# A change to a kernel

A Trainium2 kernel in raw Bass. Each change is traced through the code before it is run; then its result is given, and at the end why.

## The inputs

From the reference program:

~~~python
D_MODEL = 1024
BATCH = 1
SEQ = 512
DEPTH = 1
HEAD_DIM = 64
N_HEADS_A = 8
N_KV_A = 2
N_HEADS_B = 8
N_KV_B = 2
WIDTH_A = N_HEADS_A * HEAD_DIM
WIDTH_B = N_HEADS_B * HEAD_DIM
MIX_WIDTH = WIDTH_A + WIDTH_B
Q_BLOCK = 128
WINDOW = 128
GRID_W = 64
ROPE_THETA = 10000.0
EPS = 1e-6
D_FF = ((8 * D_MODEL + 3 * 256 - 1) // (3 * 256)) * 256
IN_COLS = (N_HEADS_A + 2 * N_KV_A + N_HEADS_B + 2 * N_KV_B) * HEAD_DIM
SPLITS = tuple(int(s) for s in np.cumsum([WIDTH_A, N_KV_A * HEAD_DIM, N_KV_A * HEAD_DIM,
                                           WIDTH_B, N_KV_B * HEAD_DIM])[:])
CHUNK = 64
MIX_WIDTH_2 = D_MODEL
ATTN_WIDTH = MIX_WIDTH_2 // 2
N_HEADS = 8
HEAD_DIM_2 = ATTN_WIDTH // N_HEADS
POOL_WIDTH = MIX_WIDTH_2 - ATTN_WIDTH
POOL_WINDOWS = (2, 4, 8, 16)
N_POOL_GROUPS = len(POOL_WINDOWS)
POOL_GROUP = POOL_WIDTH // N_POOL_GROUPS
IN_WIDTH = 3 * ATTN_WIDTH + N_HEADS + POOL_WIDTH
D_FF_2 = -(-(8 * D_MODEL) // (3 * 256)) * 256
def setup_inputs(seed=0):
    out = dict(first_inputs(seed))
    for name, value in second_inputs(seed + 1).items():
        if name != "x":
            out[name + "_2"] = value
    return out
def setup_inputs(seed=0):
    import zlib
    import numpy as np
    out = dict(_drawn_inputs(seed))
    spreads = {}
    factors = {'sink_b': 8.0}
    for name, (base, spread) in spreads.items():
        noise = np.random.default_rng([zlib.crc32(name.encode()), seed]).standard_normal(out[name].shape)
        drawn = base * np.exp(spread * noise) if base else spread * noise
        out[name] = __import__('jax').numpy.asarray(drawn.astype(out[name].dtype))
    for name, factor in factors.items():
        out[name] = (out[name] * factor).astype(out[name].dtype)
    return out
~~~

## The kernel

This version passes the check below. Parts that the changes do not touch are left out, as marked.

~~~python
import concourse.bass as bass
from concourse import mybir
from contextlib import ExitStack
F32 = mybir.dt.float32
F32R = mybir.dt.float32r
ALU = mybir.AluOpType
ACT = mybir.ActivationFunctionType
AX = mybir.AxisListType
D, S, NT, KD = 1024, 512, 4, 8
HD = 64
FC = 22
EPS = 1e-6
NEG = -1e30
SBUF0 = 16512
O_XN, O_GR, O_ID, O_IDR, O_SM = 0, 16384, 24576, 25088, 25600
O_RAW, RAW_N, RAW_B = 27648, 3, 4160
O_SPL, SPL_N, SPL_B = O_RAW + RAW_N * RAW_B, 4, 8320
O_H = O_SPL + SPL_N * SPL_B
O_Z = O_H + 32768
Z_B = 212832 - O_Z
C_GMIX, C_GN, C_PS, C_SINK, C_BF, C_SEL, C_M, C_QG, C_KG, C_N = 0, 8, 16, 20, 28, 36, 44, 52, 116, 184
class Sem:
    def __init__(self, name, handle):
        self.name, self.handle, self.n = name, handle, 0
class Queue:
    def __init__(self):
        self.items, self.seen, self.sem = [], {}, None
    def wait(self, *after):
        for t in after:
            if t is None:
                continue
            if isinstance(t, list):
                self.wait(*t)
                continue
            sem, n = t
            if self.seen.get(sem.name, 0) < n:
                self.seen[sem.name] = n
                self.items.append((None, sem.handle, n))
    def __call__(self, fn, *after):
        self.wait(*after)
        self.sem.n += 1
        self.items.append((fn, self.sem.handle, 1))
        return (self.sem, self.sem.n)
    def quiet(self, fn, *after):
        self.wait(*after)
        self.items.append((fn, None, 0))
    def dma(self, out, in_, sem, *after):
        self.wait(*after)
        sem.n += 16
        self.items.append((lambda e: e.dma_start(out, in_), sem.handle, 16))
        return (sem, sem.n)
    def last(self):
        return (self.sem, self.sem.n) if self.sem.n else None
    def run(self, eng):
        for fn, sem, n in self.items:
            if fn is None:
                eng.wait_ge(sem, n)
            elif sem is None:
                fn(eng)
            else:
                fn(eng).then_inc(sem, n)
class Slots:
    def __init__(self, slots):
        self.free = [(s, []) for s in slots]
    def take(self):
        return self.free.pop(0)
    def give(self, slot, *tokens):
        self.free.append((slot, list(tokens)))
def build_kernel(nc, a, out, stop=None, dump=None):
    ctx = ExitStack()
    def at(name, shape, dtype, off):
        return nc.alloc_sbuf_tensor_at(name, shape, dtype, offset=SBUF0 + off)
    def sem(name):
        return Sem(name, ctx.enter_context(nc.semaphore(name)))
    with ctx:
        sp, pe, dve, act, pool = Queue(), Queue(), Queue(), Queue(), Queue()
        queues = dict(pe=pe, dve=dve, act=act, pool=pool)
        def phase(name):
            for k, q in queues.items():
                q.sem = sem(f"{k}_{name}")
        marks = {}
        def now():
            return [q.last() for q in queues.values()]
        XN = at("XN", [128, NT, D], F32, O_XN)
        GR = at("GR", [128, 2, D], F32, O_GR)
        IDF = at("IDF", [128, 128], F32, O_ID)
        IDR = at("IDR", [128, 128], F32R, O_IDR)
        SMC = at("SMC", [128, C_N], F32, O_SM)
        WRK = at("WRK", [128, 512 - C_N], F32, O_SM + 4 * C_N)
        RAW = at("RAW", [128, RAW_N, RAW_B // 4], F32, O_RAW)
        SPL = at("SPL", [128, SPL_N, 2, SPL_B // 8], F32R, O_SPL)
        HT = at("HT", [128, KD, 2, S], F32R, O_H)
        def z(name, shape, dtype, off):
            n = 4
            for s in shape[1:]:
                n *= s
            assert off % 32 == 0 and off + n <= Z_B, (name, off, n, Z_B)
            return at(name, shape, dtype, O_Z + off)
        PS = ctx.enter_context(nc.psum_tensor("PS", [128, 8 * 512], F32))
        def bank(b, n=512, o=0):
            return PS[:, b * 512 + o:b * 512 + o + n]
        banks = Slots(range(8))
        wcol = [0]
        def work(n):
            c = wcol[0]
            wcol[0] += n
            assert wcol[0] <= 512 - C_N, wcol
            return WRK[:, c:c + n]
        def f(x):
            return x.bitcast(F32)
        def mm(out_, lhsT, rhs, start, stop):
            return lambda e: e.matmul(out_, lhsT, rhs, start=start, stop=stop, skip_group_check=True)
        def mm3(out_, l, r, start, stop, after=(), signal=False):
            (lh, ll), (rh, rl) = l, r
            pe.quiet(mm(out_, lh, rh, start, False), *after)
            pe.quiet(mm(out_, lh, rl, False, False))
            last = mm(out_, ll, rh, False, stop)
            return pe(last) if signal else pe.quiet(last)
        def a_copy(o, i, *after, scale=None):
            if scale is None:
                return act(lambda e: e.activation(o, i, ACT.Copy), *after)
            return act(lambda e: e.activation(o, i, ACT.Copy, scale=scale), *after)
        def a_fn(o, i, func, *after, **kw):
            return act(lambda e: e.activation(o, i, func, **kw), *after)
        def tt(q, o, x, y, op, *after):
            return q(lambda e: e.tensor_tensor(o, x, y, op), *after)
        def ts(q, o, x, s1, s2, op0, op1, *after):
            if s2 is None:
                return q(lambda e: e.tensor_scalar(o, x, s1, None, op0), *after)
            return q(lambda e: e.tensor_scalar(o, x, s1, s2, op0, op1), *after)
        def stt(o, x, s, y, op0, op1, *after):
            return dve(lambda e: e.scalar_tensor_tensor(o, x, s, y, op0, op1), *after)
        def copy(q, o, i, *after):
            return q(lambda e: e.tensor_copy(o, i), *after)
        def zero(q, o, *after):
            return q(lambda e: e.memset(o.bitcast(F32), 0.0), *after)
        o_sem = [sem(f"out{i}") for i in range(2 * NT)]
        def finish(loc=None):
            if loc is not None:
                for n, (name, ap) in enumerate(dump.items()):
                    sp.dma(out[name], ap(loc), o_sem[n], now())
            for s in o_sem:
                sp.wait((s, s.n))
            with nc.Block() as block:
                block.sync(sp.run)
                block.tensor(pe.run)
                block.vector(dve.run)
                block.scalar(act.run)
                block.gpsimd(pool.run)
        class Slot:
            def __init__(self, hi, lo, free=None):
                self.hi, self.lo, self.free, self.busy = hi, lo, free, False
        ring = [Slot(SPL[:, n, 0, :], SPL[:, n, 1, :]) for n in range(SPL_N)]
        units, turn_of = [], [0]
        def plan(src, n, slots=None):
            first = len(units)
            for i in range(src.shape[0]):
                if slots is None:
                    slot = ring[turn_of[0] % SPL_N]
                    turn_of[0] += 1
                else:
                    slot = slots[i]
                units.append((src[i], n, slot))
            return first
# ... lines 165 to 167 left out
        def w_load():
            i = wstate["load"]
            if i >= len(units):
                return
            wstate["load"] += 1
            src, n, _ = units[i]
            r = i % RAW_N
            loaded[i] = sp.dma(RAW[:, r, 0:n], src, raw_sem[r], raw_free[r])
# ... lines 176 to 191 left out
        def w_pieces(n_parts=4):
            u = {}
            def hi_():
                i = wstate["split"]
                assert i < len(units) and not units[i][2].busy and not wstate.get("open")
                wstate["split"], wstate["open"] = i + 1, True
                _, n, slot = units[i]
                slot.busy = True
                raw = RAW[:, i % RAW_N, 0:n]
                u.update(i=i, n=n, slot=slot, raw=raw, t=[a_copy(slot.hi[:, 0:n], raw, loaded[i], slot.free)])
            def lo_(p):
                w = u["n"] // n_parts
                c, slot = slice(p * w, (p + 1) * w), u["slot"]
                u["t"].append(tt(pool, slot.lo[:, c], u["raw"][:, c], f(slot.hi[:, c]), ALU.subtract,
                                 loaded[u["i"]], u["t"][0], slot.free))
                if p == n_parts - 1:
                    raw_free[u["i"] % RAW_N] = ready[u["i"]] = u["t"]
                    wstate["open"] = False
                    w_load()
            return [hi_] + [lambda p=p: lo_(p) for p in range(n_parts)]
        def w_get(i):
            while wstate["split"] <= i:
                assert w_split(), (i, wstate)
            return (units[i][2].hi, units[i][2].lo), ready[i]
        def w_done(i, tok, pump=True):
            units[i][2].busy, units[i][2].free = False, tok
            if pump:
                w_split()
        Z_QB, Z_KA, Z_KB, Z_VA, Z_VB, Z_QA = 0, 16384, 24576, 32768, 43008, 53248
        Z_PT, Z_P, Z_MSK, Z_SQ = 69632, 94208, 102400, 103936
        Z_XD, Z_ED = 8192, 40960
        XO = [z(f"XO{n}", [128, 2, 1024], F32R, o) for n, o in enumerate((Z_QA, Z_QA + 8192, Z_KA, Z_VA))]
        XD = [z(f"XD{n}", [128, 2, 1024], F32R, Z_XD + 8192 * n) for n in range(4)]
# ... lines 225 to 227 left out
        U_IN = plan(a["w1a"], 512)
        plan(a["w1"], 1024)
        U_OUT = plan(a["wo1"][0:4], 1024)
        plan(a["wo1"][4:8], 1024, xo)
        U_GU = plan(a["wgu1"], 1024)
        def plan_down(w):
            first = plan(w[0:14], 1024)
            plan(w[14:18], 1024, xd)
            plan(w[18:22], 1024)
            return first
        U_DN = plan_down(a["wd1"])
        U_FU = plan(a["wfu"], 1040)
        U_V = plan(a["wv"], 1024)
        U_QK = plan(a["wqk"], 1024)
        U_BAND = plan(a["band"], 1024)
        U_WP = plan(a["wpool"], 512)
# ... lines 244 to 246 left out
        def cut(pair, o, n):
            return pair[0][:, o:o + n], pair[1][:, o:o + n]
        def ht(k, o, n):
            return HT[:, k, 0, o:o + n], HT[:, k, 1, o:o + n]
        phase("p1")
        XT = z("XT", [128, KD, S], F32, Z_PT)
# ... lines 253 to 257 left out
        def load_xt(n, ks):
            t = sp.dma(XT[:, ks, :], a["xT"][:, ks, :], xt_sem[n])
            for k in range(ks.start, ks.stop):
                t_xt[k] = t
# ... lines 262 to 269 left out
        QA = z("QA", [128, 8, S], F32R, Z_QA)
        QB = z("QB", [128, 8, S], F32R, Z_QB)
        QBf = z("QBf", [128, 8, S], F32, Z_QB)
        KA = z("KA", [128, 2, 2, S], F32R, Z_KA)
        KB = z("KB", [128, 2, 2, S], F32R, Z_KB)
        VA = z("VA", [128, NT, 2, 320], F32R, Z_VA)
        VB = z("VB", [128, NT, 2, 320], F32R, Z_VB)
        MSK = z("MSK", [128, 384], F32, Z_MSK)
        SQ = z("SQ", [128, S], F32, Z_SQ)
        TABA = z("TABA", [128, 2, NT, HD], F32, 86016)
        TG = z("TG", [128, 4, NT, HD], F32, 88064)
        TMP = [z("TMP0", [128, 3, S], F32, 92160), z("TMP1", [128, 3, S], F32, Z_PT),
               z("TMP2", [128, 3, S], F32, Z_PT + 6144)]
        ST = [z("ST0", [128, 8, 128], F32R, 98304), z("ST1", [128, 8, 128], F32R, Z_PT + 12288)]
        STB = at("STB", [128, 8, 128], F32R, O_H + 6 * 4096)
        TABB = at("TABB", [128, 2, NT, HD], F32, O_GR + 4096)
        TB2 = at("TB2", [128, S], F32, O_GR + 6144)
        JUNK = GR[:, 0, :]
        MH = work(8)
        ONE = work(2)
# ... lines 290 to 292 left out
        def rsqrt(o, x, n, *after):
            return tt(pool, o, x, MH[:, 0:n], ALU.pow, t_mh, *after)
# ... lines 295 to 354 left out
        for _, after in tmp.free[1:] + stage.free[1:]:
# ... lines 356 to 387 left out
        def tile(i):
            return slice(i * 128, (i + 1) * 128)
        t_va, t_ka, t_vb, t_kb, t_qa, t_qb = ([None] * NT for _ in range(6))
        b1 = [banks.take() for _ in range(NT)]
        t_c1 = [None] * NT
        for k, part in enumerate(project(U_IN, (1, 1, 2, 2, 2), 512, [bank(b) for b, _ in b1],
                                         [fr for _, fr in b1], t_c1)):
# ... lines 395 to 398 left out
        def kv_norm():
# ... lines 400 to 402 left out
            T, KR = TMP[s], TMP[s2][:, 0:2, :].rearrange("p a (i n) -> p (a i) n", n=256)
# ... lines 404 to 417 left out
            def rope(x, t_x, tab, t_tab_, dst, cs):
                t1 = tt(pool, v2(per[1]), v2(x), cs[0].unsqueeze(2).to_broadcast([128, NT, 2, HD]), ALU.mult, t_x,
                        t_tab_)
                t2 = [tt(dve, v2(per[2])[:, :, :, o:o + 32], v2(x)[:, :, :, 32 - o:64 - o],
                         cs[1][:, :, o:o + 32].unsqueeze(2).to_broadcast([128, NT, 2, 32]), ALU.mult, t_x, t_tab_)
                      for o in (0, 32)]
                return tt(dve, dst, per[1], per[2], ALU.add, t1, t2)
# ... lines 425 to 430 left out
        def kv(i, t_read):
            b = b1[i][0]
            rxi = rx[:, i:i + 1]
            tv = []
            for V, o, zt in ((VA, 128, t_zv[0]), (VB, 384, t_zv[1])):
                dst = V[:, i, 0, 64:320].rearrange("p (h c) -> p h c", c=128)[:, :, 0:HD]
                tv.append(a_copy(dst, heads(bank(b, 128, o)), t_read, zt, t_rx, scale=rxi))
            for V, o, th, out_ in ((VA, 128, tv[0], t_va), (VB, 384, tv[1], t_vb)):
                dst = lambda hl: V[:, i, hl, 64:320].rearrange("p (h c) -> p h c", c=128)[:, :, 0:HD]
                tl = stt(dst(1), heads(bank(b, 128, o)), rxi, f(dst(0)), ALU.mult, ALU.subtract, tv)
                out_[i] = [th, tl]
            banks.give(b, tl)
        def kv_round(i):
            st, t_S = stage.take()
            twice = heads(kv_part["KR"][:, i, :]).unsqueeze(2).to_broadcast([128, 4, 2, HD])
            dst = lambda hl: ST[st][:, :, :].rearrange("p (h s) (c d) -> p h s c d", s=2, d=HD)[:, :, hl, :, :]
            th = a_copy(dst(0), twice, kv_part["r"], t_S)
            tl = tt(dve, dst(1), twice, f(dst(0)), ALU.subtract, th, t_S)
            if i == NT - 1:
                tmp.give(kv_part["s2"], th, tl)
            kv_part[i] = (st, [th, tl])
        def kv_turn(i):
            st, t_s = kv_part[i]
            t, (t_ka[i], t_kb[i]) = turn_halves(ST[st], t_s, [KA[:, :, :, tile(i)].rearrange("p h s t -> p (h s) t"),
                                                              KB[:, :, :, tile(i)].rearrange("p h s t -> p (h s) t")],
                                                (act, act))
            stage.give(st, t)
# ... lines 458 to 484 left out
        def round_heads(R, dst, t_r, t_S):
            th = a_copy(dst[:, :, 0:HD], R, t_r, t_S)
            return [th, tt(dve, dst[:, :, HD:128], R, f(dst[:, :, 0:HD]), ALU.subtract, th, t_S)]
        def q_a_norm(i):
            s, t_T = tmp.take()
            ss, r = work(8), work(8)
            t = a_fn(TMP[s][:, 1, :], bank(b2[i][0]), ACT.Square, t_c2[i], t_T)
            t = dve(lambda e: e.tensor_reduce(ss, heads(TMP[s][:, 1, :]), AX.X, ALU.add), t)
            t = ts(dve, ss, ss, ex64[:, i:i + 1], None, ALU.add, None, t, t_ex64)
            qa_part[i] = (s, r, rsqrt(r, ss, 8, t))
        def q_a_rope(i):
            s, r, t_r8 = qa_part[i]
            QN, T1, T2 = (TMP[s][:, n, :] for n in range(3))
            t_qn = tt(dve, heads(QN), heads(bank(b2[i][0])), r.unsqueeze(2).to_broadcast([128, 8, HD]), ALU.mult, t_r8)
            banks.give(b2[i][0], t_qn)
            cg = TG[:, 0, i, :].unsqueeze(1).to_broadcast([128, 8, HD])
            sg = TG[:, 1, i, :].rearrange("p (t d) -> p t d", t=2).unsqueeze(1).to_broadcast([128, 8, 2, 32])
            t1 = tt(pool, heads(T1), heads(QN), cg, ALU.mult, t_qn, t_tg)
            t2 = tt(dve, halves(T2), halves(QN)[:, :, ::-1, :], sg, ALU.mult, t_qn, t_tg)
            qa_part[i] = (s, [t1, t2])
        def q_a_round(i):
            s, t12 = qa_part[i]
            st, t_S = stage.take()
            t_r = tt(dve, TMP[s][:, 0, :], TMP[s][:, 1, :], TMP[s][:, 2, :], ALU.add, t12)
            t = round_heads(heads(TMP[s][:, 0, :]), ST[st], t_r, t_S)
            tmp.give(s, t)
            qa_part[i] = (st, t)
        def q_a_turn(i):
            st, t_s = qa_part[i]
            t, t_qa[i] = turn_halves(ST[st], t_s, [QA[:, 0:4, tile(i)], QA[:, 4:8, tile(i)]], (act, dve))
            stage.give(st, t)
        def q_b_raw():
            for i in range(NT):
                t_qb[i] = a_copy(QBf[:, 0:4, tile(i)], bank(b3[i][0]).rearrange("p (c d) -> p c d", d=128),
                                 t_c3[i], t_rx8, scale=rx8[:, i:i + 1])
                banks.give(b3[i][0], t_qb[i])
# ... lines 521 to 547 left out
        t_nsink = ts(dve, nsink, SMC[:, C_SINK:C_SINK + 8], -1.0, None, ALU.mult, None, t_smc)
        LAG = 3
        def zero_blocks(places, keys, *after):
            out_ = []
            for h in (0, 1):
                ks = [set(keys(2 * h)), set(keys(2 * h + 1))]
                js = sorted(ks[0] | ks[1])
                for q in (0, 1):
                    for j in js:
                        if j not in ks[q]:
                            out_ += [zero(pool, x[:, :, j - js[0], q * 128:(q + 1) * 128], *after) for x in places[h]]
            return out_
        def attend(unit, P, fill):
            n_units = len(unit)
            st = [dict() for _ in unit]
            ot = {}
            def span(kind, h):
                ks = [j for i in (2 * h, 2 * h + 1) for j in kind["keys"](i)]
                return min(ks), max(ks) + 1
            def step_scores(u):
                kind, p, h, e, i = unit[u]
                mask, sink = kind.get("mask"), kind.get("sink")
                d = st[u]
                n = 128 * len(kind["keys"](i))
                b, free = banks.take()
                t_s = kind["scores"](p, e, i, bank(b, n), free)
                (cols, cfree), (ps, pfree) = ring5.take(), p_slots.take()
                nm, den, rd = (cols[:, c:c + 1] for c in range(3))
                pt = P[:, ps, 0:n]
                if sink is not None:
                    t_sk = copy(pool, P[:, ps, n:n + 1], sink(2 * p + e), pfree, t_nsink)
                if mask is None:
                    t_m = dve(lambda e_: e_.tensor_reduce(nm, bank(b, n), AX.X, ALU.max, negate=True), t_s, cfree)
                    src = bank(b, n)
                else:
                    m, t_mask = mask(i)
                    init = 3e38 if sink is None else nsink[:, 2 * p + e:2 * p + e + 1]
                    t_m = dve(lambda e_: e_.tensor_tensor_reduce(pt, bank(b, n), m, -1.0, init, ALU.add, ALU.min, nm),
                              t_s, cfree, pfree, t_mask, t_nsink)
                    banks.give(b, t_m)
                    src = pt
                if sink is not None:
                    src, t_m = P[:, ps, 0:n + 1], [t_m, t_sk]
                d.update(cols=cols, ps=ps, pt=pt, n=n, src=src, t_m=t_m, nm=nm, den=den, rd=rd, pfree=pfree, b=b)
            def step_exp(u):
                kind, p, h, e, i = unit[u]
                d = st[u]
                nm, den, src = d["nm"], d["den"], d["src"]
                if kind.get("mask") is None:
                    d["e"] = a_fn(d["pt"], src, ACT.Exp, d["t_m"], d["pfree"], bias=nm, accum_out=den)
                    banks.give(d["b"], d["e"])
                else:
                    d["e"] = a_fn(src, src, ACT.Exp, d["t_m"], bias=nm, scale=-1.0, accum_out=den)
            def step_norm(u):
                d = st[u]
                pt, den, rd = d["pt"], d["den"], d["rd"]
                t_r = dve(lambda e_: e_.reciprocal(rd, den), d["e"])
                d["p"] = pool(lambda e_: e_.tensor_scalar(pt, pt, rd, 1.0, ALU.mult, ALU.mult), t_r, d["e"])
                ring5.give(d["cols"], d["p"])
            def step_turn(u):
                kind, p, h, e, i = unit[u]
                d = st[u]
                ks = kind["keys"](i)
                j0, j1 = span(kind, h)
                if i % 2 == 0:
                    d["pt_slot"] = kind["pt"][h].take()
                else:
                    d["pt_slot"] = st[u - 1]["pt_slot"]
                PT, free = d["pt_slot"]
                b, bfree = banks.take()
                for c in range(len(ks)):
                    fn = (lambda c: lambda e_: e_.transpose(bank(b, 128, c * 128), d["pt"][:, c * 128:(c + 1) * 128],
                                                            IDF[:, :]))(c)
                    if c == len(ks) - 1:
                        t = pe(fn, d["p"], bfree, t_idf)
                    else:
                        pe.quiet(fn, d["p"], bfree, t_idf)
                p_slots.give(d["ps"], t)
                q = (i % 2) * 128
                dst = lambda hl: PT[:, hl, ks[0] - j0:ks[-1] + 1 - j0, q:q + 128]
                blocks = bank(b, d["n"]).rearrange("p (c d) -> p c d", d=128)
                th = a_copy(dst(0), blocks, t, free)
                tl = tt(dve, dst(1), blocks, f(dst(0)), ALU.subtract, th, free)
                banks.give(b, tl)
                d["t"] = [th, tl]
            def step_pv(u, part):
                kind, p, h, e, i = unit[u]
                j0, j1 = span(kind, h)
                PT = st[u]["pt_slot"][0]
                js = list(range(j0, j1))
                cut_ = (len(js) + 1) // 2
                mine = js[:cut_] if part == 0 else js[cut_:]
                if h == 0 and e == 0 and part == 0:
                    ot[0] = banks.take()
                ob, free = ot[0]
                for j in mine:
                    first = h == 0 and e == 0 and j == j0
                    last = j == j1 - 1
                    t = mm3(bank(ob, 256, h * 256), kind["values"](p, e, j),
                            (PT[:, 0, j - j0, :], PT[:, 1, j - j0, :]), first, last and h == 1 and e == 1,
                            after=[free, st[u]["t"], st[u - 1]["t"], kind["t_v"]], signal=last)
                if part == 1:
                    kind["pt"][h].give(PT, t, st[u]["pt_slot"][1])
                    if h == 1 and e == 1:
                        banks.give(ob, *kind["done"](p, bank(ob), t))
            for n in range(n_units + LAG + 3):
                if n < n_units:
                    step_scores(n)
                if 0 <= n - 1 < n_units:
                    step_norm(n - 1)
                for fn in fill.get(n, ()):
                    fn()
                if 0 <= n - LAG < n_units:
                    step_turn(n - LAG)
                if n < n_units:
                    step_exp(n)
                for lag, part in ((LAG + 1, 0), (LAG + 2, 1)):
                    u = n - lag
                    if 0 <= u < n_units and unit[u][4] % 2 == 1:
                        step_pv(u, part)
        def pairs(kind):
            return [(kind, p, h, e, i) for p in range(4) for h in (0, 1) for e in (0, 1) for i in (2 * h, 2 * h + 1)]
        def mt(k):
            return HT[:, k, 0, :], HT[:, k, 1, :]
        t_mt = [None] * 8
        SQSA = at("SQSA", [128, S], F32, O_GR)
        SQSB = z("SQSB", [128, S], F32, Z_VA + 8192)
        def group_norm_chunk(k0, sqs, sq_state, t_free):
            def done(p, ob, t):
                k = k0 + p
                g = SMC[:, C_GN + k:C_GN + k + 1]
                hi, lo = mt(k)
                th = a_copy(hi, ob, t, t_free, scale=g)
                t_sq = a_fn(sqs if p == 0 else SQ[:, :], ob, ACT.Square, t, sq_state["free"], sq_state.get("sq"))
                tl = stt(lo, ob, g, f(hi), ALU.mult, ALU.subtract, th, t_sq, t_free)
                if p == 0:
                    sq_state["t"] = t_sq
                else:
                    sq_state["t"] = sq_state["sq"] = tt(pool, sqs, sqs, SQ[:, :], ALU.add, t_sq, sq_state["t"])
                t_mt[k] = [th, tl]
                return t_sq, tl
            return done
        def group_rstd(r, sqs, sq_state):
            b, free = banks.take()
            for i in range(NT):
                t = pe(mm(bank(b, 1, i), sqs[:, tile(i)], ONE[:, 0:1], i == 0, i == NT - 1), sq_state["t"], free, t_one)
            t = ts(dve, r, bank(b, 4), 1.0 / 512, EPS, ALU.mult, ALU.add, t)
            banks.give(b, t)
            return rsqrt(r, r, 4, t)
        def qk_scores(Q, K, keys, t_q, t_k):
            def scores(p, e, i, o, free):
                ks = keys(i)
                kk = slice(ks[0] * 128, ks[-1] * 128 + 128)
                q = Q[:, 2 * p + e, tile(i)]
                pe.quiet(mm(o, q, K[:, p // 2, 0, kk], True, False), free, t_q[i], [t_k[j] for j in ks])
                return pe(mm(o, q, K[:, p // 2, 1, kk], False, True))
            return scores
        t_tb2, rope_t = [None], {}
        def rope_piece(i, n):
            v = lambda x: x.rearrange("p c (h d) -> p c h d", d=HD)
            tb = TB2[:, :].rearrange("p (c d) -> p c d", c=4)
            if n < 4:
                c = slice(2 * (n % 2), 2 * (n % 2) + 2)
                src, dst = QBf[:, c, tile(i)], QBf[:, 4 + c.start:4 + c.stop, tile(i)]
            if n < 2:
                co = TABB[:, 0, i, :].unsqueeze(1).unsqueeze(1).to_broadcast([128, 2, 2, HD])
                rope_t[i, n] = tt(pool, v(dst), v(src), co, ALU.mult, t_qb[i], t_tabb)
            elif n < 4:
                c2 = slice(0, 4)
                x, y = ((0, 32), (32, 0))[n - 2]
                si = TABB[:, 1, i, x:x + 32].unsqueeze(1).unsqueeze(1).to_broadcast([128, 4, 2, 32])
                rope_t[i, n] = tt(pool, v(tb)[:, :, :, x:x + 32], v(QBf[:, c2, tile(i)])[:, :, :, y:y + 32], si,
                                  ALU.mult, t_qb[i], t_tb2[0], t_tabb)
            else:
                c = slice(2 * (n - 4), 2 * (n - 4) + 2)
                dst = QBf[:, 4 + c.start:4 + c.stop, tile(i)]
                rope_t[i, n] = tt(pool, dst, dst, tb[:, c, :], ALU.add, [rope_t[i, m] for m in range(4)])
                if n == 5:
                    t_tb2[0] = [rope_t[i, 4], rope_t[i, 5]]
        stb = [None]
        def q_b_round(i):
            R = QBf[:, 4:8, tile(i)].rearrange("p c (h d) -> p c h d", d=HD)
            dst = lambda o: STB[:, :, o:o + HD].rearrange("p (c h) d -> p c h d", h=2)
            th = a_copy(dst(0), R, t_tb2[0], stb[0], t_ht_free)
            stb[0] = [th, tt(dve, dst(HD), R, f(dst(0)), ALU.subtract, th)]
        def q_b_turn(i):
            t, t_qb[i] = turn_halves(STB, stb[0], [QB[:, 0:4, tile(i)], QB[:, 4:8, tile(i)]], (act, act))
            stb[0] = [stb[0], t]
        PTA = [z(f"PTA{n}", [128, 2, NT, 256], F32R, Z_PT + 8192 * n) for n in range(3)]
        PTB = [z(f"PTB{n}", [128, 2, 3, 256], F32R, Z_PT + 6144 * n) for n in range(4)]
        P = z("P", [128, 4, S], F32, Z_P)
        q_a_turn(3)
        pt_a = Slots(PTA)
        for sl in pt_a.free + p_slots.free:
            sl[1].append(now())
        t_msk = sp.dma(MSK[:, :], a["mask"][:, 0:384], c_sem[4])
        t_ht_free = []
        sqa, sqb = dict(free=[]), dict(free=[])
        def start_b():
            parts3[7]()
            w_split()
            q_b_raw()
            t_ht_free.append(pe.last())
            sqa["free"].append(now())
        va = lambda V: (lambda p, e, j: tuple(V[:, j, hl, 64 + 128 * (p // 2) - 64 * e:192 + 128 * (p // 2) - 64 * e]
                                              for hl in (0, 1)))
        keys_a = lambda i: range(NT)
        keys_b = lambda i: range(max(0, i - 1), min(NT - 1, i + 1) + 1)
        pt_b = [Slots(PTB[2:4]), Slots(PTB[0:2])]
        def zeros(kind_pt, keys, h):
            places = [[], []]
            places[h] = [x for x, _ in kind_pt[h].free]
            t = [now(), zero_blocks(places, keys, now())]
            for _, after in kind_pt[h].free:
                after.append(t)
        kind_a = dict(pt=[pt_a, pt_a], keys=keys_a, scores=qk_scores(QA, KA, keys_a, t_qa, t_ka), values=va(VA), t_v=t_va,
                      done=group_norm_chunk(0, SQSA[:, :], sqa, t_ht_free))
        kind_b = dict(pt=pt_b, keys=keys_b, scores=qk_scores(QB, KB, keys_b, t_qb, t_kb), values=va(VB), t_v=t_vb,
                      mask=lambda i: (MSK[:, 128:384] if i == 0 else MSK[:, 0:256] if i == 3 else MSK[:, 0:384], t_msk),
                      sink=lambda h: nsink[:, h:h + 1],
                      done=group_norm_chunk(4, SQSB[:, :], sqb, t_ht_free))
        ra, rb = work(4), work(4)
        t_r = {}
        def stats_a():
            t_r["a"] = group_rstd(ra, SQSA[:, :], sqa)
            for n in range(2):
                t_gr[n] = sp.dma(GR[:, n, :], a["gain"][n].to_broadcast([128, D]), g_sem[n], now())
            sqb["free"].append(pe.last())
            sqb["sq"] = sqa["sq"]
            for slot in xo:
                slot.busy, slot.free = False, pe.last()
        bo = [[None, None] for _ in range(NT)]
        t_o = {}
        def out_part(i, part, ks):
            bo[i][part] = [banks.take() for _ in range(2)]
            for c in range(2):
                for n, (u, k) in enumerate(ks):
                    t_o[i, part, c] = out_unit(i, part, c, u, k, n == 0, n == len(ks) - 1, n == len(ks) - 1)
        def out_unit(i, part, c, u, k, first, last, signal):
            pair, t_w = w_get(u)
            m = mt(k)
            b, free = bo[i][part][c]
            return mm3(bank(b), (m[0][:, tile(i)], m[1][:, tile(i)]), cut(pair, c * 512, 512), first, last,
                       after=[free if first else None, t_w, t_mt[k]], signal=signal)
        def out_3(part, ks):
            i = NT - 1
            if bo[i][part] is None:
                bo[i][part] = [banks.take() for _ in range(2)]
            for u, k in ks:
                for c in range(2):
                    t = t_o[i, part, c] = out_unit(i, part, c, u, k, k % 4 == 0, k % 4 == 3, True)
                w_done(u, t, pump=False)
        half_a = [(U_OUT + k, k) for k in range(4)]
        half_b = [(U_OUT + k, k) for k in range(4, 8)]
        t_gr = [None, None]
        fill = {}
        def put(n, fn):
            fill.setdefault(n, []).append(fn)
        put(0, parts3[6])
        put(1, start_b)
        for i in range(NT):
            for n in range(6):
                put(2 + 7 * i + n, lambda i=i, n=n: rope_piece(i, n))
            put(9 + 7 * i, lambda i=i: q_b_round(i))
            put(11 + 7 * i, lambda i=i: q_b_turn(i))
        put(32 + LAG + 3, stats_a)
        at_step = 34 + LAG + 3
        for n in range(4):
            for fn in w_pieces():
                put(at_step, fn)
                at_step += 1
        put(64 + LAG + 1, lambda: out_part(0, 0, half_a))
        put(32 + LAG, lambda: zeros(pt_b, keys_b, 0))
        put(32 + LAG + 2, lambda: zeros(pt_b, keys_b, 1))
        attend(pairs(kind_a) + pairs(kind_b), P, fill)
        t_attn = now()
        if stop == "attnB":
            return finish(locals())
        HALF = (slice(0, 512), slice(512, 1024))
        ecols = Slots([work(3) for _ in range(6)])
        def row_rstd(srcs, junk, *after):
            cols, cf = ecols.take()
            sq = [a_fn(junk[:, HALF[c]], src, ACT.Square, t, cf, *after, scale=1.0 / 32, accum_out=cols[:, c:c + 1])
                  for c, (src, t) in enumerate(srcs)]
            t = ts(dve, cols[:, 0:1], cols[:, 0:1], cols[:, 1:2], EPS, ALU.add, ALU.add, *sq)
            return cols, sq, rsqrt(cols[:, 2:3], cols[:, 0:1], 1, t)
        def add_normed(i, srcs, gain, t_gain, E, gap, *after):
            cols, sq, t_r_ = row_rstd(srcs, E[:, 1, :], *after)
            gap()
            read, t_xi = [], []
            for c, (src, t) in enumerate(srcs):
                read.append(stt(E[:, 0, HALF[c]], src, cols[:, 2:3], gain[:, HALF[c]], ALU.mult, ALU.mult,
                                t_r_, sq, t, t_gain, *after))
                t_xi.append(tt(pool if c and i < NT - 1 else dve, XN[:, i, HALF[c]], XN[:, i, HALF[c]], E[:, 0, HALF[c]], ALU.add,
                               read[-1]))
            ecols.give(cols, read)
            return read, t_xi
        def normed(i, t_xi, gain, t_gain, E, gap, *after):
            cols, sq, t_r_ = row_rstd([(XN[:, i, HALF[c]], t_xi[c]) for c in range(2)], E[:, 1, :], *after)
            gap()
            t = [stt(E[:, 1, h], XN[:, i, h], cols[:, 2:3], gain[:, h], ALU.mult, ALU.mult, t_r_, sq, t_gain, *after)
                 for h in HALF]
            ecols.give(cols, t)
            return t
        t_h = [None] * NT
        hbuf = {}
        def turn_h(E, slots):
            def turn_(i):
                s, t_n = hbuf.pop(i)
                toks = []
                for half in range(2):
                    t, t2 = turn(lambda c, half=half: E[:, s, 1, half * 512 + c * 128:half * 512 + (c + 1) * 128],
                                 t_n[half], 4, lambda hl: HT[:, 4 * half:4 * half + 4, hl, tile(i)])
                    toks.append(t2)
                slots.give(s, t)
                t_h[i] = toks
            return turn_
        def no_gap():
            pass
        def both(gaps):
            def run():
                gaps[0]()
                gaps[1]()
            return run
# ... lines 872 to 879 left out
            def gap():
                turn_(1)
                w_split()
# ... lines 883 to 889 left out
        def ffn(u0, G, SG, GP, t_low, t_high, turn_):
            sg, gp = Slots([0, 1]), Slots([0, 1])
            t_g = []
            def products(u, b, free, c0, n, first, last, done, mid=None):
                pair, t_w = w_get(u)
                for k in range(KD):
                    if k == 5 and mid:
                        mid()
                    t = mm3(bank(b, n, c0), cut(pair, k * 128, 128), ht(k, c0, n), first and k == 0, last and k == 7,
                            after=[free, t_w, t_h[c0 // 128:(c0 + n) // 128]], signal=k == 7)
                if done:
                    w_done(u, t)
                return t
# ... lines 903 to 931 left out
            def products(i, c, u, k, first, last, signal):
                pair, t_w = w_get(u)
                b, free = bs[i][c]
                return mm3(bank(b), (G[:, k, 0, tile(i)], G[:, k, 1, tile(i)]), cut(pair, c * 512, 512), first, last,
                           after=[free if first else None, t_w, t_g[k]], signal=signal)
# ... lines 937 to 948 left out
            def m(i):
                for c in range(2):
                    for k in range(14, FC):
                        toks[i, c] = products(i, c, u0 + k, k, False, k == FC - 1, k == FC - 1)
            def m3(ks):
                for k in ks:
                    for c in range(2):
                        t = toks[3, c] = products(3, c, u0 + k, k, False, k == 17, True)
                    w_done(u0 + k, t, pump=False)
            return bs, toks, m, [lambda ks=ks: m3(ks) for ks in ((18, 19), (20, 21), (14, 15), (16, 17))]
        phase("o1")
        E = z("E", [128, 2, 2, D], F32, Z_PT)
# ... lines 961 to 976 left out
        def m_o1(i):
            if i > 0:
                out_part(i, 0, half_a)
            out_part(i, 1, half_b)
            if i == 0:
                t_r["b"] = group_rstd(rb, SQSB[:, :], sqb)
# ... lines 983 to 989 left out
        G = z("G", [128, FC, 2, S], F32R, 8192)
        SG = z("SG", [128, 2, S], F32, 0)
        GP = z("GP", [128, 2, S], F32, 4096)
# ... lines 993 to 1001 left out
        E = z("E2", [128, 2, 2, D], F32, Z_ED)
        e_slots = Slots([0, 1])
        def chain_d1(i, gaps):
            s, free = e_slots.take()
            srcs = [(bank(bs[i][c][0]), t_dn[i, c]) for c in range(2)]
            read, t_xi = add_normed(i, srcs, GR[:, 0, :], t_gr[0], E[:, s, :, :], gaps[0], free, t_dead)
            for c in range(2):
                banks.give(bs[i][c][0], read[c])
            hbuf[i] = (s, normed(i, t_xi, GR[:, 1, :], t_gr[1], E[:, s, :, :], gaps[1]))
# ... lines 1011 to 1023 left out
        YH = z("YH", [128, 2, S], F32R, Z_YH)
        MSK2 = z("MSK2", [128, S], F32, Z_MK2)
        U = z("U", [128, 2, NT, S], F32R, Z_R + 16384)
        Z_L = Z_R + 32768
        LT = z("LT", [128, 4, 32], F32, Z_L)
        ZF = z("ZF", [128, 6, 32], F32, Z_L + 512)
        TRI = z("TRI", [128, S], F32, Z_L + 1280)
        CR = z("CR", [128, S], F32, Z_L + 3328)
# ... lines 1032 to 1062 left out
        t_c = [sp.dma(TRI[:, :], a["tri"], c_sem[1], t_down), sp.dma(MSK2[:, :], a["mask2"], c_sem[4], t_down)]
# ... lines 1064 to 1078 left out
        t_v = [None] * NT
        for k, part in enumerate(project(U_V, (2, 2, 2, 2), 512, [bank(b) for b, _ in bv],
                                         [fr for _, fr in bv], t_v)):
# ... lines 1082 to 1092 left out
        TL = z("TL", [128, 2, S], F32, 0)
        CH = z("CH", [128, S], F32R, Z_L + 3328)
# ... lines 1095 to 1099 left out
        hi, lo, w2 = CH[rows, :], TL[rows, 0, :], TL[rows, 1, :]
        th = a_copy(hi, crow, t, t_down)
        tl = tt(dve, lo, crow, f(hi), ALU.subtract, th, t_down)
# ... lines 1103 to 1125 left out
        P = z("P2", [128, 4, S], F32, Z_R)
        PTC = [[z(f"PTC{n}", [128, 2, 2, 256], F32R, Z_R + 8192 + 4096 * n) for n in range(2)],
               [z(f"PTC{n}", [128, 2, NT, 256], F32R, Z_R + 8192 * n) for n in (2, 3)]]
        pt_c = [Slots(x) for x in PTC]
        for sl in p_slots.free:
            sl[1].append(now())
        t_pl, t_xp = [None] * 4, [[None, None] for _ in range(NT)]
# ... lines 1133 to 1151 left out
        def pool_mix(g):
# ... lines 1153 to 1155 left out
            col = SMC[:, C_PS + g:C_PS + g + 1]
            hi, lo = mt(4 + g)
            th = a_copy(hi, bank(b), t, t_ht_free, scale=col)
            tl = stt(lo, bank(b), col, f(hi), ALU.mult, ALU.subtract, th, t_ht_free)
            banks.give(b, tl)
            t_mt[4 + g] = [th, tl]
            t_pl[g] = t
            if g == 3:
                w_done(U_WP, t, pump=False)
        def out_pool(g):
            i, c = g // 2, g % 2
            b, free = banks.take()
            for k in range(4):
                pair, t_w = w_get(U_OUT2 + k)
                m = mt(4 + k)
                t = mm3(bank(b), (m[0][:, tile(i)], m[1][:, tile(i)]), cut(pair, c * 512, 512), k == 0, k == 3,
                        after=[free, t_w, t_mt[4 + k]], signal=k == 3 or g == 7)
                if g == 7:
                    w_done(U_OUT2 + k, t, pump=False)
            t_xp[i][c] = tt(dve, XN[:, i, HALF[c]], XN[:, i, HALF[c]], bank(b), ALU.add, t)
            banks.give(b, t_xp[i][c])
        t_yh = [None, None]
        def pick(h, *after):
            o, y = YH[rows, h % 2, :], f(Y2[rows, :])
            t_yh[h % 2] = ts(pool, o, y, SMC[rows, C_SEL + h:C_SEL + h + 1], 1.0, ALU.mult, ALU.mult, t_xy, t_x0,
                             *after)
        keys_c = lambda i: range(i + 1)
        def scores_c(p, e, i, o, free):
            n = 128 * (i + 1)
            r = slice(64 * e, 64 * e + 64)
            mm3(o, (Q2[r, p, 0, tile(i)], Q2[r, p, 1, tile(i)]), (K2[r, p, 0, 0:n], K2[r, p, 1, 0:n]), True, False,
                after=[free, t_q2[p], t_k2[p]])
            t = pe(mm(o, X2[:, tile(i)], YH[:, e, 0:n], False, True), t_yh[e])
            if i == NT - 1 and p < 3:
                pick(2 * p + 2 + e, t)
            return t
        def pair_c(p, ob, t):
            hi, lo = mt(p)
            th = a_copy(hi, ob, t, t_pl)
            tl = tt(dve, lo, ob, f(hi), ALU.subtract, th, t_pl)
            t_mt[p] = [th, tl]
            return [tl]
        pick(0)
        pick(1)
        for n in range(2):
            t_gr[n] = sp.dma(GR[:, n, :], a["gain"][4 + n].to_broadcast([128, D]), g_sem[n], t_down)
        zeros(pt_c, keys_c, 0)
        kind_c = dict(pt=pt_c, keys=keys_c, scores=scores_c, mask=lambda i: (MSK2[:, S - 128 * (i + 1):], t_c[1]),
                      values=lambda p, e, j: tuple(V2[:, j, hl, p, 64 * e:64 * e + 128] for hl in (0, 1)),
                      t_v=[t_v2, t_x0], done=pair_c)
        fill = {}
        put(0, lambda: band(0))
        put(1, lambda: band(1))
        put(1, lambda: band(2))
        put(2, lambda: band(3))
        for g in range(4):
            put(3 + g, lambda g=g: pool_mix(g))
        for g in range(8):
            put(8 + 2 * g, lambda g=g: out_pool(g))
        for at_step in (4, 5, 6):
            put(at_step, w_split)
        at_step = 23
        for n in range(4):
            put(at_step, w_split)
            at_step += 3
        put(4, lambda: zeros(pt_c, keys_c, 1))
        attend(pairs(kind_c), P, fill)
        t_attn = now()
        if stop == "attn2":
            return finish(locals())
        phase("o2")
        E = z("E3", [128, 2, 2, D], F32, Z_R)
# ... lines 1228 to 1230 left out
        def m_o2(i, ks=range(4), by_unit=False):
            for c, k in ([(c, k) for k in ks for c in range(2)] if by_unit else [(c, k) for c in range(2) for k in ks]):
                u = U_OUT2 + 4 + k
                pair, t_w = w_get(u)
                m = mt(k)
                b, free = bs[i][c]
                t = t_o2[i, c] = mm3(bank(b), (m[0][:, tile(i)], m[1][:, tile(i)]), cut(pair, c * 512, 512), k == 0,
                                     k == 3, after=[free if k == 0 else None, t_w, t_mt[k]],
                                     signal=k == 3 or by_unit)
                if by_unit and c == 1:
                    w_done(u, t, pump=False)
        def add_plain(i, t, bs_i):
            outs = []
            for c, h in enumerate(HALF):
                outs.append(tt(dve, XN[:, i, h], XN[:, i, h], bank(bs_i[c][0]), ALU.add, t[i, c], t_xp[i][c]))
                banks.give(bs_i[c][0], outs[-1])
            return outs
        def chain_o2(i, gaps):
            s, free = e_slots.take()
            t_xi = add_plain(i, t_o2, bs[i])
            hbuf[i] = (s, normed(i, t_xi, GR[:, 0, :], t_gr[0], E[:, s, :, :], both(gaps), free, t_attn))
# ... lines 1252 to 1262 left out
        E = z("E4", [128, 2, 2, D], F32, Z_ED)
        e_slots = Slots([0, 1])
        def chain_d2(i, gaps):
            s, free = e_slots.take()
            t_xi = add_plain(i, t_dn, bs[i])
            t_n = normed(i, t_xi, GR[:, 1, :], t_gr[1], E[:, s, :, :], both(gaps), free, t_dead)
            e_slots.give(s, [sp.dma(out[0, tile(i), h], E[:, s, 1, h], o_sem[2 * i + c], t_n[c])
                             for c, h in enumerate(HALF)])
# ... lines 1271 to 1276 left out
    def kmajor(w, per):
        k, n = w.shape
        return w.reshape(k // (128 * per), per, 128, n).transpose(0, 2, 1, 3).reshape(-1, 128, per * n)
    def colmajor(w):
        return w.reshape(8, 128, -1, 128).transpose(2, 1, 0, 3).reshape(-1, 128, 1024)
    def gate_up(g, u):
        return c(np.stack([colmajor(g), colmajor(u)], axis=1).reshape(-1, 128, 1024))
# ... lines 1284 to 1338 left out
    def table(ang):
        ang = ang.astype(np.float32).astype(np.float64)
        co, si = np.cos(ang), np.sin(ang)
        both = np.stack([np.concatenate([co, co], axis=1), np.concatenate([-si, si], axis=1)])
        return c(both.reshape(2, 4, 128, 64).transpose(2, 0, 1, 3).astype(np.float32))
# ... lines 1344 to 1346 left out
    before, after = np.where(j >= i, 0.0, NEG), np.where(j <= i, 0.0, NEG)
# ... lines 1348 to 1351 left out
def kernel(**inputs):
    import concourse.bacc as _bacc
    from concourse import mybir as _mybir
    from concourse.bass_utils import run_bass_kernel_spmd as _run
    nc = _bacc.Bacc("TRN2", target_bir_lowering=False, num_devices=1)
    arrays = {f"in_{name}": v for name, v in pack(inputs).items()}
    aps = {name[3:]: nc.dram_tensor(name, v.shape, _mybir.dt.from_np(v.dtype), kind="ExternalInput").ap()
           for name, v in arrays.items()}
    out = nc.dram_tensor("out_0", (1, S, D), F32, kind="ExternalOutput").ap()
    build_kernel(nc, aps, out)
    r = _run(nc, [arrays], core_ids=[0])
    return r.results[0]["out_0"]
~~~

## The check

Each version is built for the chip and then run in the instruction-level simulator with its race detector on. The run must end, and the outputs must be finite and agree with the reference within bounds. A version can fail by a data race, a semaphore race, a deadlock, NaN or inf, wrong values, a read of memory that it has not written, or a refusal by the build. The simulator fills memory that was never written with NaN and refuses most reads of bytes that still belong to an earlier tile.

## Change 1, to the kernel above

~~~diff
--- before.py
+++ after.py
@@ -560,7 +560,7 @@
         def attend(unit, P, fill):
             n_units = len(unit)
             st = [dict() for _ in unit]
-            ot = {}
+            ot, later = {}, []
             def span(kind, h):
                 ks = [j for i in (2 * h, 2 * h + 1) for j in kind["keys"](i)]
                 return min(ks), max(ks) + 1
@@ -649,8 +649,8 @@
                 if part == 1:
                     kind["pt"][h].give(PT, t, st[u]["pt_slot"][1])
                     if h == 1 and e == 1:
-                        banks.give(ob, *kind["done"](p, bank(ob), t))
-            for n in range(n_units + LAG + 3):
+                        later.extend(kind["done"](p, ob, t))
+            for n in range(n_units + LAG + 4):
                 if n < n_units:
                     step_scores(n)
                 if 0 <= n - 1 < n_units:
@@ -661,10 +661,14 @@
                     step_turn(n - LAG)
                 if n < n_units:
                     step_exp(n)
-                for lag, part in ((LAG + 1, 0), (LAG + 2, 1)):
-                    u = n - lag
-                    if 0 <= u < n_units and unit[u][4] % 2 == 1:
+                if later:
+                    later.pop(0)()
+                for lag, late, part in ((3, True, 1), (2, True, 0), (2, False, 1), (1, False, 0)):
+                    u = n - LAG - lag
+                    if 0 <= u < n_units and unit[u][4] % 2 == 1 and unit[u][0]["late"](u) == late:
                         step_pv(u, part)
+            for fn in later:
+                fn()
         def pairs(kind):
             return [(kind, p, h, e, i) for p in range(4) for h in (0, 1) for e in (0, 1) for i in (2 * h, 2 * h + 1)]
         def mt(k):
@@ -677,15 +681,22 @@
                 k = k0 + p
                 g = SMC[:, C_GN + k:C_GN + k + 1]
                 hi, lo = mt(k)
-                th = a_copy(hi, ob, t, t_free, scale=g)
-                t_sq = a_fn(sqs if p == 0 else SQ[:, :], ob, ACT.Square, t, sq_state["free"], sq_state.get("sq"))
-                tl = stt(lo, ob, g, f(hi), ALU.mult, ALU.subtract, th, t_sq, t_free)
-                if p == 0:
-                    sq_state["t"] = t_sq
-                else:
-                    sq_state["t"] = sq_state["sq"] = tt(pool, sqs, sqs, SQ[:, :], ALU.add, t_sq, sq_state["t"])
-                t_mt[k] = [th, tl]
-                return t_sq, tl
+                d = {}
+                def copy_():
+                    d["h"] = a_copy(hi, bank(ob), t, t_free, scale=g)
+                def low():
+                    d["l"] = stt(lo, bank(ob), g, f(hi), ALU.mult, ALU.subtract, d["h"], t_free)
+                    t_mt[k] = [d["h"], d["l"]]
+                def square():
+                    d["sq"] = a_fn(sqs if p == 0 else SQ[:, :], bank(ob), ACT.Square, t, d["l"], sq_state["free"],
+                                   sq_state.get("sq"))
+                    banks.give(ob, d["sq"])
+                def add():
+                    if p == 0:
+                        sq_state["t"] = d["sq"]
+                    else:
+                        sq_state["t"] = sq_state["sq"] = tt(pool, sqs, sqs, SQ[:, :], ALU.add, d["sq"], sq_state["t"])
+                return [copy_, low, square, add]
             return done
         def group_rstd(r, sqs, sq_state):
             b, free = banks.take()
@@ -760,9 +771,9 @@
             t = [now(), zero_blocks(places, keys, now())]
             for _, after in kind_pt[h].free:
                 after.append(t)
-        kind_a = dict(pt=[pt_a, pt_a], keys=keys_a, scores=qk_scores(QA, KA, keys_a, t_qa, t_ka), values=va(VA), t_v=t_va,
+        kind_a = dict(late=lambda u: u < 28, pt=[pt_a, pt_a], keys=keys_a, scores=qk_scores(QA, KA, keys_a, t_qa, t_ka), values=va(VA), t_v=t_va,
                       done=group_norm_chunk(0, SQSA[:, :], sqa, t_ht_free))
-        kind_b = dict(pt=pt_b, keys=keys_b, scores=qk_scores(QB, KB, keys_b, t_qb, t_kb), values=va(VB), t_v=t_vb,
+        kind_b = dict(late=lambda u: True, pt=pt_b, keys=keys_b, scores=qk_scores(QB, KB, keys_b, t_qb, t_kb), values=va(VB), t_v=t_vb,
                       mask=lambda i: (MSK[:, 128:384] if i == 0 else MSK[:, 0:256] if i == 3 else MSK[:, 0:384], t_msk),
                       sink=lambda h: nsink[:, h:h + 1],
                       done=group_norm_chunk(4, SQSB[:, :], sqb, t_ht_free))
@@ -810,8 +821,8 @@
                 put(2 + 7 * i + n, lambda i=i, n=n: rope_piece(i, n))
             put(9 + 7 * i, lambda i=i: q_b_round(i))
             put(11 + 7 * i, lambda i=i: q_b_turn(i))
-        put(32 + LAG + 3, stats_a)
-        at_step = 34 + LAG + 3
+        put(32 + LAG + 6, stats_a)
+        at_step = 35 + LAG + 4
         for n in range(4):
             for fn in w_pieces():
                 put(at_step, fn)
@@ -1191,16 +1202,18 @@
             return t
         def pair_c(p, ob, t):
             hi, lo = mt(p)
-            th = a_copy(hi, ob, t, t_pl)
-            tl = tt(dve, lo, ob, f(hi), ALU.subtract, th, t_pl)
-            t_mt[p] = [th, tl]
-            return [tl]
+            def split():
+                th = a_copy(hi, bank(ob), t, t_pl)
+                tl = tt(dve, lo, bank(ob), f(hi), ALU.subtract, th, t_pl)
+                t_mt[p] = [th, tl]
+                banks.give(ob, tl)
+            return [split]
         pick(0)
         pick(1)
         for n in range(2):
             t_gr[n] = sp.dma(GR[:, n, :], a["gain"][4 + n].to_broadcast([128, D]), g_sem[n], t_down)
         zeros(pt_c, keys_c, 0)
-        kind_c = dict(pt=pt_c, keys=keys_c, scores=scores_c, mask=lambda i: (MSK2[:, S - 128 * (i + 1):], t_c[1]),
+        kind_c = dict(late=lambda u: True, pt=pt_c, keys=keys_c, scores=scores_c, mask=lambda i: (MSK2[:, S - 128 * (i + 1):], t_c[1]),
                       values=lambda p, e, j: tuple(V2[:, j, hl, p, 64 * e:64 * e + 128] for hl in (0, 1)),
                       t_v=[t_v2, t_x0], done=pair_c)
         fill = {}
~~~

### Trace

1. The hunks, in order.
 - `ot, later = {}, []`: a list for deferred closures.
 - `step_pv`: passes the bank number `ob` to `done`, gives no bank itself, and extends `later`. The loop grows from `n_units + LAG + 3` to `+ 4` trips.
 - Loop body: one `later.pop(0)()` per trip, four (lag, late, part) entries in place of two, and a flush after the loop.
 - `group_norm_chunk`: becomes `copy_`, `low`, `square`, `add`. Touches HT hi/lo, SQSA/SQSB, SQ and bank `ob`.
 - `kind_a`, `kind_b`, `kind_c`: gain `late`.
 - `stats_a` moves from step 38 to 41, and the first weight piece from 40 to 42.
 - `pair_c`: becomes one closure that gives the bank.

2. PV schedule. With LAG=3, a late odd unit u runs part 0 at n=u+5 and part 1 at n=u+6; a non-late one runs at u+4 and u+5. First trips: u=1 at 6 and 7; u=7 (h=1, e=1, p=0) at 12 and 13; u=9 takes the next `ot[0]` at 14. Is any part skipped or doubled where `u < 28` turns false? u=27 runs at 32 and 33, u=29 at 33 and 34, u=31 at 35 and 36. At n=33 the tuple order puts u=27 part 1 before u=29 part 0. Kind B starts with u=33 at 38 and 39. The last, u=63, runs at 68 and 69, inside range(71). For kind C, u=31 runs at 36 and 37, inside range(39). Every part runs once and in order, so `first` still opens each bank with e=0, h=0.

3. PT slots. The pair of odd u=2k+1 takes a slot in `step_turn` at n=2k+3 and gives it back at 2k+7. Turning precedes PV in a trip, so pair k+2 also takes at 2k+7, before that give. That makes three live slots, and `pt_a` has exactly three. Pair 0 takes slot 0, pair 1 slot 1, pair 2 slot 2 at n=7; slot 0 is then given and pair 3 takes it at 9. The rotation stays k mod 3. Kinds B and C have two slots per h, taken at 2k+3 and 2k+5 and next at 2k+11, after both gives. No `take` meets an empty list.

4. Overlay of PTB on PTA. `zeros(pt_b, keys_b, 0)` still runs at 35 over PTB2 and PTB3, bytes 12288 to 24576 of Z_PT, which overlap PTA1 and PTA2. Is a PV that reads those still to be issued? Pair 13 (slot 1) ended at 33 and pair 14 (slot 2) at 34. Pair 15, whose PV is at 35 and 36, is in slot 0, bytes 0 to 8192, disjoint. `zeros(..., 1)` at 37 covers bytes 0 to 12288, after the signalled last matmul at 36. Both pass `now()`, which at 37 includes that PE token. With u=29 and u=31 late, part 1 of pair 14 would have fallen at 35, after the zeroing; the predicate `u < 28` avoids it.

5. Deferred work for p=0 of kind A. At n=13 the pop comes before PV, so the list fills afterwards; the closures run at 14, 15, 16 and 17. Batches arrive at least seven trips apart, the closest being p=2 (29, drained 30 to 33) and p=3 (36, drained 37 to 40), so they never overlap. For u=63 the batch arrives at 69, `copy_` runs at 70 and the flush runs the other three before `t_attn = now()` and `phase("o1")`. No token crosses into a phase early.

6. The PSUM bank. `copy_` (ScalarE) waits on `t`, `low` (VectorE) waits on `d["h"]`, `square` (ScalarE) waits on `t, d["l"]`. The Trainium skill's PSUM page says two engines on one bank and quadrant at once collide, reads included; this chain separates the two readers. The bank is given with only `d["sq"]`. Does that lose `low`? No: square cannot start before `d["l"]` is met, so its completion implies that low and copy have finished. For kind C, `tl` waits on `th`, and the bank is given with `tl`.

7. Bank count. `ob` is held to n=16 while p=1 takes its own at 14: two accumulators, one scores bank for kind A held to `step_exp`, one transpose bank in `step_turn`. `out_part` at 68 takes two more and `stats_a` one briefly. That stays below eight. The steps 0 and 1 with b3 outstanding precede any accumulator, whose first take is now later.

8. `hi`/`lo` writes. `low` reads `f(hi)` after `d["h"]`, and both wait on `t_free`. HT chunk 6 also holds STB (8×128×4 = 4096 bytes at O_H + 6*4096). The last `q_b_turn` is put at 32, while p=2 of kind B writes chunk 6 from n=62. Its wait on the much later PE token `t` orders it behind those transposes, since matmuls complete in program order. `t_mt[0..3]` exist by n=38, before `out_part` at 68; `t_mt[4..7]` exist after the flush, before `m_o1`.

9. SQ and the sums. p=0 writes `sqs` and `add` only records `d["sq"]`. p=1 writes SQ, then the pool add waits on `d["sq"], sq_state["t"]`. p=2's square waits on `sq_state.get("sq")`, evaluated when the closure runs, after p=1's add was recorded. Thus SQ is not overwritten under the pool read.

10. `stats_a` at 41. The A batch's `add` is popped at 40, so `sqa["t"]` covers the whole sum and `sqa["sq"]` exists for `sqb["sq"] = sqa["sq"]`. At the old step 38 it would not have. The B batch first squares at 48 (arrival 45, copy 46, low 47), so `sqb["free"]`, appended at 41, is seen. SQSB spans 40960 to 43008, the tail of VA, whose last PE reader was issued at 36; `pe.last()` covers it. The GR load waits on `now()`, behind the matmuls that read SQSA; the rope tables there were last used by `rope_piece` at 28.

11. Weight pieces. Four times five closures fill steps 42 to 61. The XO slots are freed at 41, and XO0 to XO3 reuse QA, KA and the first 8192 bytes of VA. Their `free` is a PE token after the kind A scores and PV. All pieces end before the `w_get` at 68, and no other weight split is put into that window. `w_split` itself is left out; only shifted calls bear on it.

12. Kind C. p=0 arrives at 13 and splits at 14, after `t_pl` is filled by `pool_mix` at 3 to 6. p=3 arrives at 37 and splits at 38, before `m_o2` reads `t_mt`. `pair_c` reads `t_pl` inside the closure, when the list is complete. `band` and the body top of `pool_mix` are left out, with their call steps unchanged.

13. Deadlock. Each wait names a token already created when the closure runs, so every wait points backwards in one creation order and no cycle can form. ScalarE and VectorE operand memories and types match the previous forms, so legality is unchanged.

14. Weighing. The riskiest new access is the delayed PV read of PTA near the PTB zeroing at 35. It is closed by `late=lambda u: u < 28`, which keeps pair 14's part 1 at 34, together with pair 15 sitting in slot 0. Next is the bank given on `d["sq"]` alone, closed by square's wait on `d["l"]`. No fault was found, so the forecast is that the version passes.

Verdict before the run: it passes the check (chance of passing: 94 in 100).

### Result

The version passed the check.

## Why change 1 passed

A near version failed with a data race:

~~~text
PsumBankConflict: PSUM bank conflict (core 0): DVE READ(PS) and the earlier Activation READ(PS) both use PSUM bank 5, partitions 0-31, and nothing orders them: the earlier instruction is Activation instruction #99 and engine DVE is only synchronized with Activation instructions through #97.
Prior Instruction I-9615 : ACT Activation wait:S[act_p1]>=66 out=[dt.float32@SQSA_86_set:[[512, 128], [1, 512]]] in=[dt.float32@PS_set+2560:[[4096, 128], [1, 512]], 0, 1, 0] func=ActivationFunctionType.Square  update:S[act_p1]++1
[cut]
~~~

From that version to this one:

~~~diff
--- before.py
+++ after.py
@@ -685,10 +685,11 @@
                 def copy_():
                     d["h"] = a_copy(hi, bank(ob), t, t_free, scale=g)
+                def low():
+                    d["l"] = stt(lo, bank(ob), g, f(hi), ALU.mult, ALU.subtract, d["h"], t_free)
+                    t_mt[k] = [d["h"], d["l"]]
                 def square():
-                    d["sq"] = a_fn(sqs if p == 0 else SQ[:, :], bank(ob), ACT.Square, t, sq_state["free"],
+                    d["sq"] = a_fn(sqs if p == 0 else SQ[:, :], bank(ob), ACT.Square, t, d["l"], sq_state["free"],
                                    sq_state.get("sq"))
-                    tl = stt(lo, bank(ob), g, f(hi), ALU.mult, ALU.subtract, d["h"], t_free)
-                    banks.give(ob, d["sq"], tl)
-                    t_mt[k] = [d["h"], tl]
+                    banks.give(ob, d["sq"])
                 def add():
                     if p == 0:
@@ -696,5 +697,5 @@
                     else:
                         sq_state["t"] = sq_state["sq"] = tt(pool, sqs, sqs, SQ[:, :], ALU.add, d["sq"], sq_state["t"])
-                return [copy_, square, add]
+                return [copy_, low, square, add]
             return done
         def group_rstd(r, sqs, sq_state):
@@ -821,6 +822,6 @@
             put(9 + 7 * i, lambda i=i: q_b_round(i))
             put(11 + 7 * i, lambda i=i: q_b_turn(i))
-        put(32 + LAG + 4, stats_a)
-        at_step = 34 + LAG + 3
+        put(32 + LAG + 6, stats_a)
+        at_step = 35 + LAG + 4
         for n in range(4):
             for fn in w_pieces():
~~~

The place most likely to break is the accumulator bank, now read by three closures spread over several trips.

ScalarE copies and squares it, and VectorE reads it in `low`. `low` waits on `d["h"]`, and `square` waits on `t, d["l"]`. The three reads therefore form one chain, and `banks.give(ob, d["sq"])` covers all of them.

The near version's Square waited only on `t` and the `sq_state` tokens, while the VectorE subtract waited only on `d["h"]` and `t_free`. Its message fits exactly: Activation instruction #99 is a Square into SQSA (so `p == 0`) from `PS_set+2560`, which is 5 × 512, bank 5. DVE was synchronised only through #97. By the order of a trip, #98 is the exponential of `step_exp` and #97 the copy of `step_turn`, which a VectorE subtract there waits on; the closure's own copy is one earlier, #96. Moving the subtract ahead and adding `d["l"]` to Square's waits removes that pair.

The deciding rule comes from the message and the Trainium skill's PSUM page: two engines on one bank and quadrant must be ordered, read against read included.

The delayed PV reads are safe because `late=lambda u: u < 28` ends pair 14 at step 34, before the zeroing at 35, and pair 15 lies in slot 0. `stats_a` at 41 follows the last kind A `add` at 40. The simulator pass does not show how a chip behaves.

The trace in hindsight. The forecast was right. Step 6 decided it: it set the ScalarE–VectorE collision rule against `d["h"]` and `d["l"]`, and the wait on `d["l"]` is the link the near version lacked. Recounting the PV steps (33, 34, 35, 36), the closure steps (37 to 40), the weight pieces (42 to 61) and the PTA/PTB bytes gives the same numbers. One remark in step 10 is false if read as saying that `sqa["sq"]` would not exist at step 38: it exists from the p=1 `add` at 25, and what would be missing at 38 is the square and `add` of p=3, at 39 and 40. Step 11 leans partly on the left-out `w_split`, and step 12 on `band` and the top of `pool_mix`, as both say. The pass settles their doubts for the simulator only.

To carry over. When work that reads one PSUM bank from ScalarE and VectorE is split into deferred closures, check that every pair of those reads is joined by a token, two reads included, and that the token given with the bank covers them all.
